# A change to a kernel

A Trainium2 kernel in raw Bass. Each change is traced through the code before it is run; then its result is given, and at the end why.

## The inputs

From the reference program:

~~~python
D_MODEL = 1024
BATCH = 1
SEQ = 512
DEPTH = 1
GRID_W = 64
HEAD_DIM = 64
NA_HEADS = 8
NA_WIN_H = 8
NA_WIN_W = 16
GQA_HEADS = 8
GQA_KV_HEADS = 2
Q_BLOCK = 128
ROPE_THETA = 10000.0
PEER_HEADS = 8
PEER_NKEYS = 128
PEER_EXPERTS = PEER_NKEYS * PEER_NKEYS
PEER_QDIM = 256
PEER_HALF = PEER_QDIM // 2
PEER_TOPK = 16
PEER_CHUNK = 128
EPS = 1e-6
NA_WIDTH = NA_HEADS * HEAD_DIM
GQA_Q_WIDTH = GQA_HEADS * HEAD_DIM
GQA_KV_WIDTH = GQA_KV_HEADS * HEAD_DIM
IN_SPLITS = (NA_WIDTH, NA_WIDTH, NA_WIDTH, GQA_Q_WIDTH, GQA_KV_WIDTH, GQA_KV_WIDTH, D_MODEL, D_MODEL)
IN_WIDTH = sum(IN_SPLITS)
IN_SPLIT_POINTS = tuple(int(p) for p in np.cumsum(IN_SPLITS)[:-1])
PLE_DIM = 256
D_MIX_SSD = D_MODEL
D_MIX_CONV = D_MODEL
D_MIX = D_MIX_SSD + D_MIX_CONV
SSD_HEAD_DIM = 64
SSD_HEADS = D_MIX_SSD // SSD_HEAD_DIM
SSD_GROUPS = 2
HEADS_PER_GROUP = SSD_HEADS // SSD_GROUPS
D_STATE = 64
SSD_CONV_W = 4
CHUNK = 128
SSD_CONV_DIM = D_MIX_SSD + 2 * SSD_GROUPS * D_STATE
SC_CONV_W = 3
def setup_inputs(seed=0):
    out = dict(first_inputs(seed))
    for name, value in second_inputs(seed + 1).items():
        if name != "x":
            out[name + "_2"] = value
    return out
def setup_inputs(seed=0):
    import zlib
    import numpy as np
    out = dict(_drawn_inputs(seed))
    spreads = {}
    factors = {'gqa_q_norm_g': 3.447, 'gqa_k_norm_g': 3.252, 'ssd_conv_b_2': 3.496, 'd_skip_2': 2.843}
    for name, (base, spread) in spreads.items():
        noise = np.random.default_rng([zlib.crc32(name.encode()), seed]).standard_normal(out[name].shape)
        drawn = base * np.exp(spread * noise) if base else spread * noise
        out[name] = jnp.asarray(drawn.astype(out[name].dtype))
    for name, factor in factors.items():
        out[name] = (out[name] * factor).astype(out[name].dtype)
    return out
~~~

## The kernel

This version passes the check below. Parts that the changes do not touch are left out, as marked.

~~~python
from contextlib import ExitStack
import numpy as np
import concourse.bass as bass
from concourse import mybir
F32 = mybir.dt.float32
F32R = mybir.dt.float32r
U32 = mybir.dt.uint32
BF16 = mybir.dt.bfloat16
ALU = mybir.AluOpType
ACT = mybir.ActivationFunctionType
AX = mybir.AxisListType.X
P = 128
SEQ = 512
TT = SEQ // P
D = 1024
KT = D // P
EPS = 1e-6
GRID_W = 64
# ... lines 19 to 24 left out
KEY0 = (0, P // 2, P + P // 2, SEQ - KEYS)
ROPE_THETA = 10000.0
PK = 128
# ... lines 28 to 30 left out
SLOTS = PH * TOPK
GT = TT - 1
# ... lines 33 to 59 left out
B_MERGE = 5
B_OUT = B_MERGE + KT
B_PQ = B_OUT + 2
# ... lines 63 to 66 left out
WIN = 2048
# ... lines 68 to 89 left out
def by_col(ap):
    return ap.rearrange("p (r c) -> p c r", c=GRID_W)
def col_rows(ap):
    return ap.rearrange("p (c r) -> p c r", r=SEQ // GRID_W)
def mid(ap, n):
    return ap.unsqueeze(1).broadcast_to([ap.shape[0], n, ap.shape[1]])
class Core:
    def __init__(self, nc, ctx, t):
        self.nc, self.t = nc, t
        sb = lambda name, shape, dt=F32: ctx.enter_context(nc.sbuf_tensor(name, shape, dt))
        self.X = sb("x_res", [P, TT, D])
        self.XT = sb("XT", [P, KT, SEQ])
        self.tab = sb("tab_sb", [P, NTAB])
        self.cols = sb("cols_sb", [P, NCOL])
        self.rows = sb("rows_sb", [P, NROW])
        self.ss = sb("ss", [P, TT])
        self.ms = sb("ms", [P, TT])
        self.rn = sb("rn", [P, TT])
        self.half = sb("half", [P, 48])
        self.bank = [ctx.enter_context(nc.psum_tensor(f"bank{i}", [P, 512], F32)) for i in range(8)]
        self.w_loaded = [ctx.enter_context(nc.semaphore(f"w_loaded{i}")) for i in range(RING)]
        self.ur = sb("ur", [P, 2, KT * P])
        self.ar = sb("ar", [P, 2, SEQ])
        self.squared, self.meaned, self.rooted, self.scaled, self.turned, self.out_a, self.out_d = signals(
            nc, ctx, "squared meaned rooted scaled turned out_a out_d")
# ... lines 115 to 117 left out
        self.xhi, self.xlo, self.whi, self.wlo, self.stored = signals(nc, ctx, "x_hi x_lo w_hi w_lo o_stored")
# ... lines 119 to 121 left out
    def ring(self, ctx, name):
        self.W = ctx.enter_context(self.nc.sbuf_tensor(name, [P, RING, WBLK], F32))
    def w(self, b, n, cols=P):
        return self.W[:, b % RING, 0:n].rearrange("p (k c) -> p k c", c=cols)
    def load_w(self, sp, b):
        sp.dma_start(self.W[:, b % RING, :], self.t["w_stream"][b]).then_inc(self.w_loaded[b % RING], 16)
    def link(self, dve, ins):
        self.steps += 1
        ins.then_inc(self.step, 1)
        dve.wait_ge(self.step, self.steps)
    def wait_w(self, pe, b):
        pe.wait_ge(self.w_loaded[b % RING], 16 * (b // RING + 1))
def signals(nc, ctx, names):
    return [ctx.enter_context(nc.semaphore(n)) for n in names.split()]
N_FIRST, N_EXPERTS, N_FINAL, N_PRE, N_POST = range(5)
def norm_sums(act, c, src, junk, made=None, at=0):
    for tt in range(TT):
        if made is not None:
            act.wait_ge(made, at + tt + 1)
        act.activation(junk[:, tt], src[:, tt], ACT.Square, accum_out=c.ss[:, tt:tt + 1]).then_inc(c.squared, 1)
def norm_rsqrt(pool, c, n):
    pool.wait_ge(c.squared, (n + 1) * TT)
# ... lines 144 to 157 stand in the diff
ROWS_X, ROWS_BIAS, ROWS_V, ROWS_RAW = (0,) * RAW, (1, 1, 1, 1), (5, 5, 1, 1), tuple(PK // RAW + n for n in (5, 5, 1, 1))
def transposes_pe(pe, c, src, n):
    pe.wait_ge(c.scaled, SCALED[n])
    for kt in range(KT):
        if kt >= 4 and n in HALVES:
            pe.wait_ge(c.xlo, HALVES[n] + kt - 3)
        elif kt >= 4:
            pe.wait_ge(c.out_d if kt % 2 else c.out_a, OUT[n] + kt // 2 - 1)
        for tt in range(TT):
            mm = pe.transpose(c.bank[kt % 4][:, tt * P:(tt + 1) * P], src[:, tt, kt * P:(kt + 1) * P], c.ident)
        mm.then_inc(c.turned, 1)
def transposed_pe(pe, c, n):
    pe.wait_ge(c.out_a, OUT[n] + KT // 2)
    pe.wait_ge(c.out_d, OUT[n] + KT // 2)
def gains_act(act, c, col, n):
    for kt in range(0, KT, 2):
        act.wait_ge(c.turned, n * KT + kt + 1)
        act.activation(c.XT[:, kt], c.bank[kt % 4][:], ACT.Copy, scale=1.0 if col is None else c.cols[:, col + kt:col + kt + 1]).then_inc(c.out_a, 1)
def gains_dve(dve, c, col, n):
    for kt in range(1, KT, 2):
        dve.wait_ge(c.turned, n * KT + kt + 1)
        gain = 1.0 if col is None else c.cols[:, col + kt:col + kt + 1]
        dve.tensor_scalar(c.XT[:, kt], c.bank[kt % 4][:], gain, None, ALU.mult).then_inc(c.out_d, 1)
def halves_act(act, c, col, n, Xh):
    for kt in range(KT):
        act.wait_ge(c.turned, n * KT + kt + 1)
        act.activation(Xh[:, kt], c.bank[kt % 4][:], ACT.Copy, scale=c.cols[:, col + kt:col + kt + 1]).then_inc(c.xhi, 1)
def halves_dve(dve, c, col, n, Xh, Xl):
    for kt in range(KT):
        dve.wait_ge(c.xhi, HALVES[n] + kt + 1)
        dve.scalar_tensor_tensor(out=Xl[:, kt], in0=c.bank[kt % 4][:], scalar=c.cols[:, col + kt:col + kt + 1],
                                 in1=Xh[:, kt].bitcast(F32), op0=ALU.mult, op1=ALU.subtract).then_inc(c.xlo, 1)
def phase_project(c, a):
    nc, t = c.nc, c.t
    with ExitStack() as ctx:
        HN = a.y
        Xh, Xl = c.Xh, c.Xl
        Wh = [ctx.enter_context(nc.sbuf_tensor(f"Ih{i}", [P, IN_PIECE], F32R)) for i in range(3)]
        Wl = [ctx.enter_context(nc.sbuf_tensor(f"Il{i}", [P, IN_PIECE], F32R)) for i in range(3)]
# ... lines 197 to 201 left out
        (grp, grp_a, grp_d, set0, hsum, hroot, roped, rturn, rout, rout_d, va_kept, pieced) = signals(
            nc, ctx, "grp grp_a grp_d set0 hsum hroot roped rturn rout rout_d va_kept pieced")
# ... lines 204 to 209 left out
        ends = {i: b for i, (b, part) in enumerate(IN_PIECES) if i + 1 == N or IN_PIECES[i + 1][0] != b}
        def piece(i):
            b, part = IN_PIECES[i]
            return c.W[:, b % RING, part * IN_PIECE:(part + 1) * IN_PIECE]
        def bank(g):
            return c.bank[4 * (1 - g // 4 % 2) + g % 4]
        def project_out(g, copy, sem):
# ... lines 217 to 225 left out
            elif g < 16:
                copy(col_rows(a.kT[:, i]), by_col(src[:]), 1.0).then_inc(sem, 1)
            else:
                copy(col_rows(a.qz[0:64, 2 * i]), by_col(src[0:64, :]), DH ** -0.5)
                copy(col_rows(a.qz[64:128, 2 * i + 1]), by_col(src[64:128, :]), DH ** -0.5).then_inc(sem, 1)
        @block.sync
        def _(sp):
            for tt in range(TT):
                sp.dma_start(c.X[:, tt], t["x"][tt * P:(tt + 1) * P, :]).then_inc(c.row_in[tt], 16)
            for to, name in ((c.tab, "tab"), (c.cols, "cols"), (c.rows, "rows")):
# ... lines 236 to 238 left out
            for b in range(5):
                sp.wait_ge(grp, 4 * (b + 1))
# ... lines 241 to 246 left out
        def _(act):
            copy = lambda o, i, s: act.activation(o, i, ACT.Copy, scale=s)
            def hi(i):
                c.wait_w(act, IN_PIECES[i][0])
                if i - 3 in ends:
                    act.wait_ge(grp, 4 * (ends[i - 3] + 1))
                elif i >= 3:
                    act.wait_ge(pieced, i - 2 - IN_PIECES[i - 3][0])
                act.activation(Wh[i % 3][:], piece(i), ACT.Copy).then_inc(c.whi, 1)
            def out(b):
                for g in range(4 * b, 4 * b + 4, 2 if b in (B_QB, B_KVB, B_QA) else 1):
                    act.wait_ge(grp, g + 1)
# ... lines 259 to 263 left out
            for tt in range(TT):
                act.wait_ge(c.row_in[tt], 16)
                act.activation(HN[:, tt], c.X[:, tt], ACT.Square, accum_out=c.ss[:, tt:tt + 1]).then_inc(c.squared, 1)
            for i in range(3):
                hi(i)
            act.wait_ge(c.const_in, CONST_FIRST)
            halves_act(act, c, C_G1, T_FIRST, Xh)
            for i in range(3, N):
                hi(i)
                if i - 3 in ends:
                    out(ends[i - 3])
                if i == TURN + 3:
                    for h in range(0, HEADS, 2):
                        act.wait_ge(rturn, h + 1)
                        act.activation(a.qzb[:, h], c.bank[h % 4][:], ACT.Copy, scale=DH ** -0.5).then_inc(rout, 1)
                    act.wait_ge(rturn, HEADS + 1)
                    act.activation(a.kTb, c.bank[HEADS % 4][:], ACT.Copy).then_inc(rout, 1)
# ... lines 281 to 294 left out
        def _(dve):
            def lo(i):
                dve.wait_ge(c.whi, i + 1)
                dve.tensor_tensor(Wl[i % 3][:], piece(i), Wh[i % 3][:].bitcast(F32), ALU.subtract).then_inc(c.wlo, 1)
            def out(b):
                for g in range(4 * b + 1, 4 * b + 4, 2):
                    dve.wait_ge(grp, g + 1)
# ... lines 302 to 306 left out
            for tt in range(TT):
                dve.wait_ge(c.row_in[tt], 16)
                dve.tensor_scalar(HN[:, tt], c.X[:, tt], c.rn[:, tt:tt + 1], None, ALU.mult).then_inc(c.scaled, 1)
# ... lines 310 to 312 left out
            halves_dve(dve, c, C_G1, T_FIRST, Xh, Xl)
# ... lines 314 to 333 left out
            link(dve.tensor_tensor(QK, S1, mid(c.rows[:, R_GQK:R_GQK + ATT_W + P], TT), ALU.mult))
# ... lines 335 to 347 left out
            for tt in range(TT):
                for n0 in range(KV_HEADS):
                    o = qpad[:, tt, 4 * n0:4 * n0 + 4, 64 * n0:64 * n0 + 64]
                    cut = slice(256 * n0, 256 * n0 + 256)
# ... lines 352 to 366 left out
        def _(pe):
            pe.wait_ge(c.const_in, CONST_FIRST)
            transposes_pe(pe, c, HN, T_FIRST)
            def products(i):
                b, part = IN_PIECES[i]
                width = 256 if b == B_KVB else 512
                ks = IN_PIECE // width
                pe.wait_ge(c.wlo, i + 1)
                if b == 0:
                    pe.wait_ge(c.xlo, S_PROJECT + ks * (part + 1))
                for n in range(4):
                    g = 4 * b + n
                    if part == 0:
# ... lines 380 to 383 left out
                    for k2 in range(ks):
                        k = part * ks + k2
                        first, last = k == 0, k == KT - 1
                        if b in (B_KA, B_QA):
                            cut = slice(k2 * 512 + n * P, k2 * 512 + (n + 1) * P)
                            wh, wl, ps = Wh[i % 3][:, cut], Wl[i % 3][:, cut], bank(g)[:]
                            pe.matmul(ps, wh, Xh[:, k], start=first, stop=False)
                            pe.matmul(ps, wh, Xl[:, k], start=False, stop=False)
                            mm = pe.matmul(ps, wl, Xh[:, k], start=False, stop=last)
                        else:
                            cut = slice(k2 * width, (k2 + 1) * width)
                            wh, wl, ps = Wh[i % 3][:, cut], Wl[i % 3][:, cut], bank(g)[:, 0:width]
                            xh = Xh[:, k, n * P:(n + 1) * P]
                            pe.matmul(ps, xh, wh, start=first, stop=False)
                            pe.matmul(ps, xh, wl, start=False, stop=False)
                            mm = pe.matmul(ps, Xl[:, k, n * P:(n + 1) * P], wh, start=False, stop=last)
                    if i in ends:
                        mm.then_inc(grp, 1)
# ... lines 402 to 415 left out
def phase_attend(c, a):
# ... lines 417 to 419 left out
    with ExitStack() as ctx:
        Pr = c.XT[:, 0:PR]
        PT = c.XT[:, PR:2 * PR].rearrange("p a (t w) -> p a t w", w=P)
# ... lines 423 to 425 left out
        mx = ctx.enter_context(nc.sbuf_tensor("mx", [P, UNITS], F32))
# ... lines 427 to 429 left out
        scored, maxed, negated, expd, turned, pt_a, pt_d, weighed, inverted, y_out, v_placed = signals(
# ... lines 431 to 434 left out
        def _(sp):
            rows = t["va"].rearrange("(r c) d -> c r d", c=GRID_W)
            for at in range(2 * TT - 1):
                sp.dma_start(vp[at], rows[at * 8:at * 8 + 16]).then_inc(v_placed, 16)
# ... lines 439 to 444 left out
        def width(u):
            return SEQ if u < HEADS * TT else KEYS
# ... lines 447 to 449 left out
        def _(pe):
            for i in range(UNITS + 3):
# ... lines 452 to 462 left out
                if 0 <= u < UNITS:
# ... lines 464 to 468 left out
                    mm.then_inc(turned, 1)
# ... lines 470 to 487 left out
        def _(dve):
            for i in range(UNITS + 4):
                u = i - 3
                if 0 <= u < UNITS and u % 2:
                    dve.wait_ge(turned, u + 1)
# ... lines 493 to 495 left out
                if i < UNITS:
# ... lines 497 to 499 left out
                    if h < HEADS:
                        if q == 0:
                            dve.wait_ge(c.row_in[h % 2], 16 * (ROWS_BIAS[h % 2] + h // 2 + 1))
                        dve.wait_ge(turned, i - PR + 1)
# ... lines 504 to 510 left out
                if u >= 0 and u % TT == TT - 1:
                    at = u // TT
                    h, cut = head(at), slice(TT * at, TT * (at + 1))
                    dve.wait_ge(expd, TT * (at + 1))
                    dve.reciprocal(ri[:, cut], rs[:, cut]).then_inc(inverted, 1)
                    dve.wait_ge(inverted, at + 1)
                    dve.wait_ge(weighed, TT * (at + 1))
                    dve.tensor_tensor(a.y[:, :, h * DH:(h + 1) * DH], psY[at % 2][:, 0:TT * DH].rearrange("p (t w) -> p t w", w=DH),
                                      bc(ri[:, cut], DH), ALU.mult).then_inc(y_out, 1)
        @block.scalar
        def _(act):
            for i in range(UNITS + 3):
                u = i - 3
                if 0 <= u < UNITS and u % 2 == 0:
                    act.wait_ge(turned, u + 1)
                    if u >= PR:
                        act.wait_ge(weighed, u - PR + 1)
                    act.activation(PT[:, u % PR].rearrange("p a b -> p (a b)")[:, 0:width(u)], psT[u % 3][:, 0:width(u)], ACT.Copy).then_inc(pt_a, 1)
                if i < UNITS:
                    act.wait_ge(negated, i + 1)
                    if PR <= i < HEADS * TT:
                        act.wait_ge(turned, i - PR + 1)
                    src = psS[i % 3][:] if i < HEADS * TT else Pr[:, i % PR, 0:KEYS]
                    act.activation(Pr[:, i % PR, 0:width(i)], src, ACT.Exp, bias=nm[:, i:i + 1], accum_out=rs[:, i:i + 1]).then_inc(expd, 1)
def phase_merge(c, a, gat):
# ... lines 536 to 542 stand in the diff
        Wh = [sb(f"Ph{i}", [P, PIECE], F32R) for i in range(2)]
        Wl = [sb(f"Pl{i}", [P, PIECE], F32R) for i in range(2)]
# ... lines 545 to 563 stand in the diff
            act.activation(Wh[i % 2][:], src, ACT.Copy).then_inc(c.whi, 1)
        def lo(dve, i):
            dve.wait_ge(c.whi, W_MERGE + i + 1)
            dve.tensor_tensor(Wl[i % 2][:], piece(i)[1], Wh[i % 2][:].bitcast(F32), ALU.subtract).then_inc(c.wlo, 1)
        @block.sync
        def _(sp):
            sp.dma_start(gat.x[:], c.t["norm2"]).then_inc(c.const_in, 16)
            for b in range(5, B_PQ):
                if b < B_OUT:
                    sp.wait_ge(grp, 4 * (b - B_MERGE + 1))
                else:
                    sp.wait_ge(c.wlo, W_MERGE + GP + OP * (b - B_OUT + 1))
                c.load_w(sp, b + RING)
        @block.tensor
        def _(pe):
# ... lines 579 to 609 stand in the diff
                for part in range(OP):
                    i = GP + nh * OP + part
                    pe.wait_ge(c.wlo, W_MERGE + i + 1)
                    for tt in range(TT):
                        tok, ps = slice(tt * P, (tt + 1) * P), c.bank[4 * nh + tt][:]
                        for k2 in range(KT // OP):
                            k, cut = part * (KT // OP) + k2, slice(k2 * 512, (k2 + 1) * 512)
                            pe.matmul(ps, Xh[:, k, tok], Wh[i % 2][:, cut], start=k == 0, stop=False)
                            pe.matmul(ps, Xh[:, k, tok], Wl[i % 2][:, cut], start=False, stop=False)
                            mm = pe.matmul(ps, Xl[:, k, tok], Wh[i % 2][:, cut], start=False, stop=k == KT - 1)
# ... lines 620 to 642 stand in the diff
                hi(act, i)
            act.wait_ge(c.xlo, S_MERGED + KT)
            norm_sums(act, c, c.X, junk, added, TT)
            halves_act(act, c, C_G2, T_EXPERTS, Xh)
        @block.gpsimd
        def _(pool):
            norm_rsqrt(pool, c, N_EXPERTS)
        @block.vector
        def _(dve):
            def lo_merged(k):
                dve.wait_ge(c.xhi, S_MERGED + k + 1)
# ... lines 654 to 666 stand in the diff
                for j in range(2):
                    dve.wait_ge(grp, 4 * m + 3 + j)
                    dve.wait_ge(gated, 2 * m + j + 1)
# ... lines 670 to 675 stand in the diff
                    lo(dve, i)
                for tt in range(TT):
                    dve.wait_ge(xg, nh * OG + OP + tt)
                    xs = c.X[:, tt, nh * 512:(nh + 1) * 512]
# ... lines 680 to 690 stand in the diff
        i0, i1, i2, self.hied, self.loed, self.done, self.gelud, k0, k1, t0, t1 = signals(
            c.nc, ctx, "u_in0 u_in1 u_in2 u_hi u_lo u_done u_gelud ue_kept0 ue_kept1 ue_tabled0 ue_tabled1")
        self.u_in, self.kept, self.tabled = (i0, i1, i2), (k0, k1), (t0, t1)
        third = c.XT[:, 0:2].rearrange("p a b -> p (a b)")
        self.raw = [x.rearrange("p (k e) -> p k e", e=P) for x in (c.ur[:, 0], c.ur[:, 1], third)]
    def buffers(self, ctx, name):
        made = [ctx.enter_context(self.c.nc.sbuf_tensor(f"{name}{i}", [P, KT, P], F32R)) for i in range(4)]
        self.Uh, self.Ul = made[0:2], made[2:4]
    def table_done(self, eng):
        for half in range(2):
            eng.wait_ge(self.tabled[half], TABLED)
    def load(self, sp, n):
        if n < PK:
            if n >= 3:
                sp.wait_ge(self.loed, n - 2)
            sp.dma_start(self.raw[n % 3], self.c.t["u"][n]).then_inc(self.u_in[n % 3], 16)
    def turn(self, sp, n):
        self.load(sp, n + 3)
        sp.wait_ge(self.gelud, n + 1)
        sp.dma_start(self.c.t["early"][n], self.c.ar[:, n % 2, 0:DN]).then_inc(self.kept[n % 2], 16)
    def hi(self, act, n, end=PK):
        if n < end:
            act.wait_ge(self.u_in[n % 3], 16 * (n // 3 + 1))
            if n >= 2:
                act.wait_ge(self.done, n - 1)
            act.activation(self.Uh[n % 2][:], self.raw[n % 3], ACT.Copy).then_inc(self.hied, 1)
    def lo(self, dve, n):
        if n < PK:
            dve.wait_ge(self.hied, n + 1)
            dve.tensor_tensor(self.Ul[n % 2][:], self.raw[n % 3], self.Uh[n % 2][:].bitcast(F32), ALU.subtract).then_inc(self.loed, 1)
    def products(self, pe, n, bank, part=0, parts=1):
        c, r = self.c, n % 2
        if part == 0:
# ... lines 724 to 727 left out
        for k in range(part * KT // parts, (part + 1) * KT // parts):
            pe.matmul(ps, h[:, k], c.Xh[:, k, 0:DN], start=k == 0, stop=False)
            pe.matmul(ps, h[:, k], c.Xl[:, k, 0:DN], start=False, stop=False)
            mm = pe.matmul(ps, l[:, k], c.Xh[:, k, 0:DN], start=False, stop=k == KT - 1)
        if part == parts - 1:
            mm.then_inc(self.done, 1)
    def gelu(self, act, n, bank):
# ... lines 735 to 739 left out
        self.hi(act, n + 2, EARLY)
class Gathered:
    def __init__(self, c, ctx):
        sb = lambda name, shape, dt=F32: ctx.enter_context(c.nc.sbuf_tensor(name, shape, dt))
# ... lines 744 to 748 left out
        self.rows, self.ready, self.gelud, self.gated, self.used = signals(c.nc, ctx, "ga_rows ga_ready ga_gelud ga_gated ga_used")
        self.landed = signals(c.nc, ctx, " ".join(f"ga_in{i}" for i in range(RG)))
    def buffers(self, *rows):
        self.ring = rows
# ... lines 753 to 768 left out
def phase_query(c, SC):
    nc = c.nc
    NQ = 2 * PH
    with ExitStack() as ctx:
        sb = lambda name, shape, dt=F32: ctx.enter_context(nc.sbuf_tensor(name, shape, dt))
        Xh, Xl = c.Xh, c.Xl
        Wh = [sb(f"Qh{i}", [P, KT, P], F32R) for i in range(2)]
        Wl = [sb(f"Ql{i}", [P, KT, P], F32R) for i in range(2)]
        keys = sb("keys_sb", [P, NQ, PK])
        qT = sb("qT", [P, 2, SEQ])
# ... lines 779 to 789 left out
        def _(sp):
            sp.dma_start(keys[:], c.t["keys"]).then_inc(c.const_in, 16)
            b = B_PQ
            sp.wait_ge(c.wlo, W_QUERY + 4)
            c.load_w(sp, b + RING)
        @block.tensor
        def _(pe):
            for g in range(NQ + 1):
                if g < NQ:
                    pe.wait_ge(c.wlo, W_QUERY + g + 1)
                    if g >= 4:
                        pe.wait_ge(qd if g % 2 else qa, g // 2 - 1)
                    h, l, ps = Wh[g % 2], Wl[g % 2], c.bank[g % 4][:]
                    for k in range(KT):
                        pe.matmul(ps, h[:, k], Xh[:, k], start=k == 0, stop=False)
                        pe.matmul(ps, h[:, k], Xl[:, k], start=False, stop=False)
                        mm = pe.matmul(ps, l[:, k], Xh[:, k], start=False, stop=k == KT - 1)
# ... lines 807 to 814 left out
                for tt in range(TT):
                    cut = slice(tt * P, (tt + 1) * P)
# ... lines 817 to 819 left out
        def _(act):
            copy = lambda o, i: act.activation(o, i, ACT.Copy)
            def hi(g):
                if g < NQ:
                    c.wait_w(act, B_PQ + g // 4)
                    if g >= 2:
                        act.wait_ge(qg, g - 1)
                    act.activation(Wh[g % 2][:], piece(g), ACT.Copy).then_inc(c.whi, 1)
            hi(0)
            hi(1)
            for g in range(NQ + 2):
                hi(g + 2)
# ... lines 832 to 837 left out
        def _(dve):
            def lo(g):
                if g < NQ:
                    dve.wait_ge(c.whi, W_QUERY + g + 1)
                    dve.tensor_tensor(Wl[g % 2][:], piece(g), Wh[g % 2][:].bitcast(F32), ALU.subtract).then_inc(c.wlo, 1)
# ... lines 843 to 851 left out
def phase_table(c, ijg, early, SC, gat):
# ... lines 853 to 861 left out
    with ExitStack() as ctx:
# ... lines 863 to 872 left out
        def view(n, w=None, dt=F32):
# ... lines 874 to 876 left out
            return x if w is None else x.rearrange("p (a b) -> p a b", b=w)
# ... lines 878 to 887 left out
        sgt = SC[:, GT].rearrange("p a b -> p (a b)")
        rows = c.XT[:, 2:].rearrange("p (r j) t -> p r (j t)", j=2)
        gat.buffers(*(rows[:, i] for i in range(3)), sgt[:, 0:D], sgt[:, D:2 * D])
# ... lines 891 to 893 left out
        part = S2.bitcast(U32).rearrange("p (n s) -> p n s", s=SLOTS)
# ... lines 895 to 917 left out
        def _(sp):
# ... lines 919 to 921 left out
            def store(quarter):
                sp.wait_ge(copied, 2 * QSL * (quarter + 1))
                for j in range(PIECES):
                    cut = slice(j * PK // PIECES, (j + 1) * PK // PIECES)
                    quads = slice(j * PK // PIECES // Q_BLK, (j + 1) * PK // PIECES // Q_BLK)
# ... lines 927 to 941 left out
        def _(pool):
            pool.memset(ones, 1).then_inc(onesd, 1)
            pool.wait_ge(gat.ready, 1)
            for s in range(DOTS_TABLE):
                gat.fetch(pool, s)
# ... lines 947 to 982 left out
        def _(act):
# ... lines 984 to 989 left out
            def turned(n):
                tt = n - 1
                act.wait_ge(t3, n)
                act.activation(ijg[:, :, tt * P:(tt + 1) * P], c.bank[4][:, 0:3 * P].rearrange("p (a b) -> p a b", b=P), ACT.Copy).then_inc(t3o, 1)
            def weigh(j):
                act.wait_ge(hot_made, 2 * j + 2)
                for k in range(ON_ACT):
                    one = hot[0][j % 2][:, k]
                    last = act.activation(one, one, ACT.Copy, scale=ijg[:, 2, j * S + k:j * S + k + 1])
                last.then_inc(weighed_a, 1)
            def slices(tt, e):
                weigh(tt * NSL)
                for s in range(NSL):
# ... lines 1003 to 1008 left out
                    for q in range(2):
# ... lines 1010 to 1012 left out
                        act.activation(o, c.bank[2 * (s % 2) + q][:].rearrange("p (k i) -> p i k", k=Q), ACT.Copy).then_inc(copied, 1)
                    if s % (NSL // E_SLICES) == NSL // E_SLICES - 1:
                        early.gelu(act, e + s * E_SLICES // NSL, EB)
                        if s == NSL // 2 - 1 and tt < DT - 1:
                            turned(tt + 2)
# ... lines 1018 to 1022 left out
            early.hi(act, 0)
            early.hi(act, 1)
# ... lines 1025 to 1027 left out
            turned(1)
# ... lines 1029 to 1035 left out
        def _(dve):
            count = {"dot": 0, "lo": 0}
            def fill(dots, los):
                while count["dot"] < dots or count["lo"] < los:
# ... lines 1040 to 1042 left out
                    if count["dot"] < dots:
                        gat.dot(dve, count["dot"])
                        count["dot"] += 1
            def link(ins, then=None):
                c.steps += 1
                ins.then_inc(c.step, 1)
                if then is not None:
                    then()
                dve.wait_ge(c.step, c.steps)
            def gates(n):
# ... lines 1053 to 1055 left out
                gate = gat.gate[:] if n == 0 else out3[:, 2]
                dve.tensor_tensor(gate.rearrange("p (h k) -> p h k", h=PH), b16, bc(gs[:, 1], TOPK), ALU.mult).then_inc(chosen, 1)
                dve.wait_ge(chosen, n + 1)
            def choose(n, e):
# ... lines 1060 to 1066 left out
                tt = (GT, *range(DT))[n]
# ... lines 1068 to 1123 left out
                dve.tensor_tensor(b16, b16, bc(gs[:, 0], TOPK), ALU.subtract).then_inc(gdiff, 1)
# ... lines 1125 to 1160 left out
                if n == 0:
                    dve.scalar_tensor_tensor(out=gat.idx[:], in0=out3[:, 0], scalar=float(PK), in1=out3[:, 1], op0=ALU.mult, op1=ALU.add).then_inc(gat.ready, 1)
# ... lines 1163 to 1181 left out
            dve.wait_ge(gat.rows, 1)
# ... lines 1183 to 1192 left out
def phase_experts(c, early, gat):
# ... lines 1194 to 1202 left out
    with ExitStack() as ctx:
        sb = lambda name, shape, dt=F32: ctx.enter_context(nc.sbuf_tensor(name, shape, dt))
# ... lines 1205 to 1292 left out
        def _(act):
# ... lines 1294 to 1300 left out
            def hi_v(q):
                if q < PK:
# ... lines 1303 to 1305 left out
                    act.activation(Vh[q % RV][:], Vr[q % RR][:], ACT.Copy).then_inc(v_hi, 1)
            def hi_h(q):
                if q < PK:
# ... lines 1309 to 1311 left out
                    act.activation(Hh[q % RV][:], A[q % RA][:], ACT.Copy).then_inc(h_hi, 1)
# ... lines 1313 to 1322 left out
            for p in range(PK):
# ... lines 1324 to 1327 left out
                if p == turn + 1:
                    act.wait_ge(gat.used, SLOTS)
                    act.activation(gat.hid[:], gat.hid[:], ACT.Gelu).then_inc(gat.gelud, 1)
        @block.vector
        def _(dve):
# ... lines 1333 to 1344 left out
            def lo_v(q):
                if q < PK:
# ... lines 1347 to 1349 left out
                    dve.tensor_tensor(Vl[q % RV][:], Vr[q % RR][:], Vh[q % RV][:].bitcast(F32), ALU.subtract).then_inc(v_lo, 1)
            def lo_h(q):
                if q < PK:
                    dve.wait_ge(h_hi, q + 1)
                    dve.tensor_tensor(Hl[q % RV][:], A[q % RA][:], Hh[q % RV][:].bitcast(F32), ALU.subtract).then_inc(h_lo, 1)
# ... lines 1355 to 1367 left out
            for p in range(PK):
# ... lines 1369 to 1376 left out
                if p == turn + 2:
                    dve.wait_ge(gat.gelud, 1)
                    dve.wait_ge(cleared, 1)
                    dve.tensor_tensor(gat.hid[:], gat.hid[:], gat.gate[:], ALU.mult).then_inc(gat.gated, 1)
                    dve.wait_ge(gat.gated, 1)
# ... lines 1382 to 1384 left out
            dve.wait_ge(gat.used, 2 * SLOTS)
# ... lines 1386 to 1401 left out
def phase_between(c, raw, Xh, Xl):
    nc, t = c.nc, c.t
    with ExitStack() as ctx:
# ... lines 1405 to 1425 left out
        def _(dve):
            dve.wait_ge(c.rooted, N_FINAL + 1)
            for tt in range(TT):
                dve.tensor_scalar(c.X[:, tt], c.X[:, tt], c.rn[:, tt:tt + 1], None, ALU.mult).then_inc(xnorm, 1)
            dve.wait_ge(c.const_in, CONST_FINAL)
            for tt in range(TT):
                dve.wait_ge(xnorm, tt + 1)
                dve.tensor_tensor(c.X[:, tt], c.X[:, tt], nf[:], ALU.mult).then_inc(xready, 1)
            dve.wait_ge(c.rooted, N_PRE + 1)
            dve.wait_ge(xready, TT)
            for tt in range(TT):
                dve.tensor_scalar(HN[:, tt], c.X[:, tt], c.rn[:, tt:tt + 1], None, ALU.mult).then_inc(c.scaled, 1)
# ... lines 1438 to 1443 left out
        sb = lambda name, shape: ctx.enter_context(nc.sbuf_tensor(name, shape, F32))
# ... lines 1445 to 1451 left out
def phase_mixer_in(c, m_, raw, Xh, Xl):
    nc = c.nc
    with ExitStack() as ctx:
        sb = lambda name, shape, dt=F32: ctx.enter_context(nc.sbuf_tensor(name, shape, dt))
        Wh = [sb(f"Wh{i}", [P, WIN], F32R) for i in range(2)]
        Wl = [sb(f"Wl{i}", [P, WIN], F32R) for i in range(2)]
# ... lines 1458 to 1464 left out
        zero, grp, padded, convd, silud, dto, c_out, z_out, vdone, aexp, sexp, sln, sstep = signals(
# ... lines 1466 to 1476 left out
        def _(sp):
            for b in range(RAW, NI):
                sp.wait_ge(c.wlo, W_PRE + b - RAW + 1)
# ... lines 1480 to 1485 left out
        def _(pe):
# ... lines 1487 to 1495 left out
            def w(b, stride, at, n):
                return lambda k: tuple(x[b % 2][:, k * stride + at:k * stride + at + n] for x in (Wh, Wl))
            for n in range(NX):
                pe.wait_ge(c.wlo, W_PRE + n // 2 + 1)
                if n >= 4:
                    pe.wait_ge(padded, n - 3)
                group(c.bank[n % 4][:], w(n // 2, 2 * P, n % 2 * P, P), x_all).then_inc(grp, 1)
            pe.wait_ge(c.wlo, W_PRE + I_DT + 1)
            for tt in range(TT):
                mm = group(c.bank[7][:, tt * SH:(tt + 1) * SH], x_tok(tt), w(I_DT, SH, 0, SH))
            mm.then_inc(grp, 1)
            for n in range(NZ):
                b, tt = I_Z + n // TT, n % TT
                pe.wait_ge(c.wlo, W_PRE + b + 1)
                if n >= 3:
                    pe.wait_ge(z_out, n - 2)
                group(c.bank[4 + n % 3][:, 0:ZC], x_tok(tt), w(b, ZC, 0, ZC)).then_inc(grp, 1)
            pe.wait_ge(padded, NX)
            for m in range(KT):
# ... lines 1515 to 1520 left out
                for j in range(4):
                    b = I_SC + 2 * m + j // 2
                    pe.wait_ge(c.wlo, W_PRE + b + 1)
                    group(c.bank[4 * (m % 2) + j][:], w(b, P, j % 2 * KT * P, P), x_all).then_inc(grp, 1)
        @block.scalar
        def _(act):
            def hi(b):
                if b < NI:
                    raw.wait(act, b)
                    if b >= 2:
                        act.wait_ge(grp, done(b - 2))
                    act.activation(Wh[b % 2][:], raw.slot[b % RAW], ACT.Copy).then_inc(c.whi, 1)
# ... lines 1533 to 1537 left out
            for n in range(NX):
                if n % 2 == 0:
                    hi(n // 2 + 1)
                act.wait_ge(grp, n + 1)
                if n >= 2:
                    act.wait_ge(convd, n - 1)
                act.activation(pad[:, n % 2, CONV_W - 1:], c.bank[n % 4][:], ACT.Copy).then_inc(padded, 1)
# ... lines 1545 to 1549 left out
            act.activation(aneg, c.rows[:, R_ALOG:R_ALOG + SH], ACT.Exp).then_inc(aexp, 1)
# ... lines 1551 to 1553 left out
            for n in range(NZ):
# ... lines 1555 to 1557 left out
                act.wait_ge(grp, G_Z + n + 1)
                act.activation(m_.zs[:, tt, (n // TT) * ZC:(n // TT + 1) * ZC], c.bank[4 + n % 3][:, 0:ZC], ACT.Silu).then_inc(z_out, 1)
            for m in range(KT):
                bk = c.bank[4 * (m % 2):4 * (m % 2) + 4]
                hi(I_SC + 2 * m + 1)
                act.wait_ge(grp, G_SC + 4 * m + 1)
                if m >= 2:
                    act.wait_ge(vdone, m - 1)
                act.activation(cs[:, m % 2], bk[0][:], ACT.Copy).then_inc(c_out, 1)
                hi(I_SC + 2 * m + 2)
                act.wait_ge(grp, G_SC + 4 * m + 4)
                act.activation(zz[:, m % 2], bk[3][:], ACT.Silu).then_inc(z_out, 1)
        @block.vector
        def _(dve):
            link = lambda ins: c.link(dve, ins)
            def lo(b):
                if b < NI:
                    dve.wait_ge(c.whi, W_PRE + b + 1)
                    dve.tensor_tensor(Wl[b % 2][:], raw.slot[b % RAW], Wh[b % 2][:].bitcast(F32), ALU.subtract).then_inc(c.wlo, 1)
# ... lines 1577 to 1592 left out
            dve.wait_ge(grp, G_DT + 1)
# ... lines 1594 to 1619 left out
            for m in range(KT):
                bk = c.bank[4 * (m % 2):4 * (m % 2) + 4]
                lo(I_SC + 2 * m + 1)
                dve.wait_ge(grp, G_SC + 4 * m + 2)
# ... lines 1624 to 1631 left out
                dve.wait_ge(grp, G_SC + 4 * m + 3)
# ... lines 1633 to 1635 left out
def phase_scan(c, m_):
# ... lines 1637 to 1639 left out
    with ExitStack() as ctx:
        sb = lambda name, shape: ctx.enter_context(nc.sbuf_tensor(name, shape, F32))
# ... lines 1642 to 1663 left out
        yT = lambda kt: m_.xs[:].rearrange("p t d -> p (t d)")[:, kt * SEQ:(kt + 1) * SEQ]
# ... lines 1665 to 1706 left out
        def _(pe):
# ... lines 1708 to 1712 left out
            for cc in range(TT):
# ... lines 1714 to 1718 left out
                mm.then_inc(turned, 1)
# ... lines 1720 to 1722 left out
            def decays(v):
                cc, g = divmod(v, SG)
                rows, tok = slice(64 * g, 64 * g + 64), slice(cc * P, (cc + 1) * P)
# ... lines 1726 to 1743 left out
            for v in range(UN):
                cc, g = divmod(v, SG)
                rows, tok = slice(64 * g, 64 * g + 64), slice(cc * P, (cc + 1) * P)
# ... lines 1747 to 1751 left out
                if cc >= 1:
                    pe.wait_ge(stv, cc)
                    pe.matmul(c.bank[4][:], CT[rows, tok], st[rows, :], start=True, stop=True).then_inc(offd, 1)
# ... lines 1755 to 1760 left out
                if cc + 1 < TT:
                    pe.matmul(c.bank[5][rows, :], bt[:, cc, rows], xdd[:, cc % 2, g * GW:(g + 1) * GW], start=True, stop=True).then_inc(stg, 1)
            for kt in range(KT):
                if kt == 0:
                    pe.wait_ge(yn, TT)
                if kt >= 4:
                    pe.wait_ge(c.out_d if kt % 2 else c.out_a, OUT[T_SCAN] + kt // 2 - 1)
                for tt in range(TT):
                    mm = pe.transpose(c.bank[kt % 4][:, tt * P:(tt + 1) * P], y[:, tt, kt * P:(kt + 1) * P], c.ident)
                mm.then_inc(c.turned, 1)
        @block.scalar
        def _(act):
# ... lines 1773 to 1776 left out
            for cc in range(TT):
                act.wait_ge(turned, cc + 1)
                act.activation(m_.xs[:, cc, 0:512], c.bank[0][:], ACT.Copy).then_inc(x_out, 1)
                act.activation(bt[:, cc], c.bank[2][:, 0:P], ACT.Copy).then_inc(x_out, 1)
            for i in range(UN + 2):
# ... lines 1782 to 1789 left out
                if 1 <= i <= UN:
                    nh, tt = divmod(i - 1, TT)
                    act.wait_ge(halfd, i)
                    act.activation(m_.mx[:, tt, nh * 512:(nh + 1) * 512], c.bank[6 + (i - 1) % 2][:], ACT.Copy).then_inc(half_out, 1)
            for kt in range(0, KT, 2):
                act.wait_ge(c.turned, T_SCAN * KT + kt + 1)
                act.activation(yT(kt), c.bank[kt % 4][:], ACT.Copy).then_inc(c.out_a, 1)
        @block.vector
        def _(dve):
# ... lines 1799 to 1802 left out
            dve.tensor_tensor(dst[:], acs[:, 1], acs[:, 0], ALU.subtract).then_inc(decs, 1)
            for cc in range(TT):
                dve.wait_ge(turned, cc + 1)
# ... lines 1806 to 1854 left out
            for kt in range(1, KT, 2):
                dve.wait_ge(c.turned, T_SCAN * KT + kt + 1)
                dve.tensor_copy(yT(kt), c.bank[kt % 4][:]).then_inc(c.out_d, 1)
def phase_mixer_out(c, m_):
    nc, t = c.nc, c.t
    with ExitStack() as ctx:
# ... lines 1861 to 1863 left out
        (in0, grp, out0, s1, s2, pg, gg, gsig, xo) = signals(
            nc, ctx, "o_in0 o_grp o_out o_s1 o_s2 o_pg o_gg o_gsig o_xo")
        block = ctx.enter_context(nc.Block())
        yssdT = m_.xs[:].rearrange("p t d -> p (t d)").rearrange("p (k s) -> p k s", k=KT)
        MX, junk = m_.mx, m_.zs
        GR = 2 * TT
        @block.sync
        def _(sp):
            sp.dma_start(pT[:], t["pT"]).then_inc(in0, 16)
            sp.dma_start(npost[:], t["norm_post"]).then_inc(c.const_in, 16)
            for nh in range(2):
                sp.wait_ge(grp, TT * (nh + 1))
                c.load_w(sp, B_GATE + nh)
            out = t["out"].rearrange("(t p) d -> p t d", p=P)
            for g in range(GR):
                nh, tt = divmod(g, TT)
                sp.wait_ge(xo, g + 1)
                sp.dma_start(out[:, tt, nh * 512:(nh + 1) * 512], c.X[:, tt, nh * 512:(nh + 1) * 512]).then_inc(c.stored, 16)
            sp.wait_ge(c.stored, 16 * GR)
        @block.tensor
        def _(pe):
            for nh in range(2):
# ... lines 1886 to 1888 left out
                for tt in range(TT):
                    for k in range(KT):
                        mm = pe.matmul(c.bank[4 * nh + tt][:], yssdT[:, k, tt * P:(tt + 1) * P], w[:, k], start=k == 0, stop=k == KT - 1)
                    mm.then_inc(grp, 1)
# ... lines 1893 to 1933 left out
        def _(dve):
            for g in range(GR):
                nh, tt = divmod(g, TT)
                mx = MX[:, tt, nh * 512:(nh + 1) * 512]
                dve.wait_ge(grp, g + 1)
# ... lines 1939 to 1941 left out
            for tt in range(TT):
                dve.tensor_scalar(MX[:, tt], MX[:, tt], c.rn[:, tt:tt + 1], None, ALU.mult).then_inc(s1, 1)
# ... lines 1944 to 1946 left out
            for tt in range(TT):
                dve.wait_ge(s2, tt + 1)
                dve.tensor_tensor(c.X[:, tt], c.X[:, tt], MX[:, tt], ALU.add).then_inc(c.scaled, 1)
# ... lines 1950 to 1961 left out
        sb = lambda name, shape: ctx.enter_context(c.nc.sbuf_tensor(name, shape, F32))
# ... lines 1963 to 1969 left out
def build(nc, t, upto=99):
    with ExitStack() as ctx:
        c = Core(nc, ctx, t)
        with ExitStack() as tmp:
            c.Xh, c.Xl = (tmp.enter_context(nc.sbuf_tensor(n, [P, KT, SEQ], F32R)) for n in ("XH", "XL"))
            gat = Gathered(c, tmp)
# ... lines 1976 to 2010 left out
        if upto < 10:
            dumped = ctx.enter_context(nc.semaphore("dumped"))
            with nc.Block() as block:
                @block.sync
                def _(sp):
                    sp.dma_start(t["out"].rearrange("(t p) d -> p t d", p=P), c.X[:] if upto != 1 else c.XT[:].rearrange("p a b -> p (a b)").rearrange("p (t d) -> p t d", t=TT)).then_inc(dumped, 16)
# ... lines 2017 to 2020 left out
def _tables():
# ... lines 2022 to 2028 left out
    for s, pos in enumerate((tok // GRID_W, tok % GRID_W)):
        ang = pos.astype(np.float32)[:, None] * inv[None, :]
        co, si = np.cos(ang).astype(np.float32), np.sin(ang).astype(np.float32)
        for f in range(2):
            at = s * 2 * nf + f * nf
            for tt in range(TT):
                rows = slice(tt * P, (tt + 1) * P)
# ... lines 2036 to 2038 left out
def _bias(rpb):
    rows = SEQ // GRID_W
# ... lines 2041 to 2064 left out
    cut = lambda a, n: slice(a, a + n)
# ... lines 2066 to 2106 left out
def kernel(**inputs):
# ... lines 2108 to 2115 left out
    tensors["va"] = nc.dram_tensor("va_rows", (SEQ, ATT_W), F32).ap()
# ... lines 2117 to 2122 left out
~~~

## The check

Each version is built for the chip and then run in the instruction-level simulator with its race detector on. The run must end, and the outputs must be finite and agree with the reference within bounds. A version can fail by a data race, a semaphore race, a deadlock, NaN or inf, wrong values, a read of memory that it has not written, or a refusal by the build. The simulator fills memory that was never written with NaN and refuses most reads of bytes that still belong to an earlier tile. The race detector takes semaphore waits and drains, with what follows from them, as order. Queue order serves between TensorE's matmuls and transposes, except in the row-tile case below; on another engine it does not order a compute instruction's write after an earlier compute instruction's read, whatever the distance. It also counts as data races, when nothing orders them, two engines on one PSUM bank and 32-partition quadrant, reads included; two matmuls from different row tiles of one tiling mode into one bank and quadrant; and two Pool instructions in which different Q7 cores both read or both write the same 16 partitions, the cores being counted from each operand's start partition. A wait on an engine's compute instruction covers its earlier compute instructions. Most reads of SBUF or PSUM bytes last written under another tensor's name are refused, padding included.

## Change 1, to the kernel above

~~~diff
--- before.py
+++ after.py
@@ -144,14 +144,14 @@
     pool.tensor_scalar(c.ms[:], c.ss[:], 1.0 / D, EPS, ALU.mult, ALU.add).then_inc(c.meaned, 1)
     pool.wait_ge(c.meaned, n + 1)
     pool.tensor_tensor(c.rn[:], c.ms[:], c.half[:, 0:TT], ALU.pow).then_inc(c.rooted, 1)
-S_PROJECT, S_MERGED, S_EXPERTS, S_PRE = (KT * i for i in range(4))
+S_PROJECT, S_TURNED, S_MERGED, S_EXPERTS, S_PRE = (KT * i for i in range(5))
 IN_PIECE = 512
 IN_PIECES = [(b, part) for b in range(5) for part in range(4 if b == B_KVB else 8)]
 W_MERGE = len(IN_PIECES)
-W_QUERY = W_MERGE + 2 * KT + 2 * 4
+W_QUERY = W_MERGE + 3 * KT + 2 * 4
 W_PRE = W_QUERY + 2 * PH
 T_FIRST, T_MERGE, T_EXPERTS, T_PRE, T_SCAN, T_POST = range(6)
-OUT = {T_MERGE: 0, T_SCAN: KT // 2, T_POST: KT}
+OUT = {T_SCAN: 0, T_POST: KT // 2}
 HALVES = {T_FIRST: S_PROJECT, T_EXPERTS: S_EXPERTS, T_PRE: S_PRE}
 SCALED = {T_FIRST: TT, T_EXPERTS: 2 * TT, T_PRE: 3 * TT, T_POST: 4 * TT}
 CONST_FIRST, CONST_GAIN2, CONST_KEYS, CONST_FINAL, CONST_SSD, CONST_POST = 48, 64, 80, 96, 112, 128
@@ -536,7 +536,9 @@
     nc = c.nc
     with ExitStack() as ctx:
         sb = lambda name, shape, dt=F32: ctx.enter_context(nc.sbuf_tensor(name, shape, dt))
-        yT, mT = sb("yT", [P, KT, SEQ]), sb("mT", [P, KT, SEQ])
+        yh, yl = (sb(n, [P, KT, SEQ], F32R) for n in ("yTh", "yTl"))
+        mT_rows = a.y
+        mT = a.y[:].rearrange("p t d -> p (t d)").rearrange("p (k s) -> p k s", s=SEQ)
         sg = c.ur[:].rearrange("p r (j t) -> p r j t", j=2)
         Xh, Xl = c.Xh, c.Xl
         PIECE = KT * P
@@ -545,19 +547,22 @@
         (grp, gated, halfd, merged, xg, added) = signals(
             nc, ctx, "m_grp gated halved merged x_grp x_added")
         block = ctx.enter_context(nc.Block())
-        GP = 2 * KT
+        GP = 3 * KT
         OP = 4
         OG = OP - 1 + TT
-        yT_as_rows = yT[:].rearrange("p a b -> p (a b)").rearrange("p (t d) -> p t d", t=TT)
-        junk = mT[:].rearrange("p a b -> p (a b)").rearrange("p (t d) -> p t d", t=TT)
+        junk = c.XT[:].rearrange("p a b -> p (a b)").rearrange("p (t d) -> p t d", t=TT)
+        def turned(y, kt, dt=None):
+            o, i = y[:, kt], c.bank[4 + kt % 4][:]
+            o = o if dt is None else o.bitcast(dt)
+            return (by_col(o), col_rows(i)) if kt < 4 else (o, i)
         def piece(i):
-            b, part = (B_MERGE + i // 2, i % 2) if i < GP else (B_OUT + (i - GP) // OP, (i - GP) % OP)
+            b, part = (B_MERGE + i // 3, i % 3) if i < GP else (B_OUT + (i - GP) // OP, (i - GP) % OP)
             return b, c.W[:, b % RING, part * PIECE:(part + 1) * PIECE]
         def hi(act, i):
             b, src = piece(i)
             c.wait_w(act, b)
             if 2 <= i < GP + 2:
-                act.wait_ge(grp, 4 * ((i - 2) // 2) + i % 2 + 1)
+                act.wait_ge(grp, 4 * ((i - 2) // 3) + (1, 2, 4)[(i - 2) % 3])
             elif i >= GP + 2:
                 nh, part = divmod(i - 2 - GP, OP)
                 act.wait_ge(xg, nh * OG + (OG if part == OP - 1 else part + 1))
@@ -579,31 +584,35 @@
             def turn_y():
                 for kt in range(KT):
                     if kt >= 4:
-                        pe.wait_ge(c.out_d if kt % 2 else c.out_a, OUT[T_MERGE] + kt // 2 - 1)
+                        pe.wait_ge(c.xlo, S_TURNED + kt - 3)
                     for tt in range(TT):
                         mm = pe.transpose(c.bank[4 + kt % 4][:, tt * P:(tt + 1) * P], a.y[:, tt, kt * P:(kt + 1) * P], c.ident)
                     mm.then_inc(c.turned, 1)
-                transposed_pe(pe, c, T_MERGE)
             for m in range(KT):
                 bk = c.bank[4 * (m % 2):4 * (m % 2) + 4]
-                w = c.w(B_MERGE + m, 24 * P)
                 if m >= 2:
                     pe.wait_ge(gated, 2 * (m - 1))
                     pe.wait_ge(halfd, 2 * (m - 1))
                 for j in range(2):
-                    pe.wait_ge(c.wlo, W_MERGE + 2 * m + j + 1)
+                    i = 3 * m + j
+                    pe.wait_ge(c.wlo, W_MERGE + i + 1)
                     for k in range(KT):
                         cut = slice(k * P, (k + 1) * P)
-                        pe.matmul(bk[j][:], Wh[j][:, cut], Xh[:, k], start=k == 0, stop=False)
-                        pe.matmul(bk[j][:], Wh[j][:, cut], Xl[:, k], start=False, stop=False)
-                        mm = pe.matmul(bk[j][:], Wl[j][:, cut], Xh[:, k], start=False, stop=k == KT - 1)
+                        pe.matmul(bk[j][:], Wh[i % 2][:, cut], Xh[:, k], start=k == 0, stop=False)
+                        pe.matmul(bk[j][:], Wh[i % 2][:, cut], Xl[:, k], start=False, stop=False)
+                        mm = pe.matmul(bk[j][:], Wl[i % 2][:, cut], Xh[:, k], start=False, stop=k == KT - 1)
                     mm.then_inc(grp, 1)
                 if m == 0:
                     turn_y()
-                c.wait_w(pe, B_MERGE + m)
+                i = 3 * m + 2
+                pe.wait_ge(c.wlo, W_MERGE + i + 1)
                 for j in range(2):
-                    for k in range(4):
-                        mm = pe.matmul(bk[2 + j][:], w[:, 2 * KT + 4 * j + k], yT[:, 4 * j + k], start=k == 0, stop=k == 3)
+                    pe.wait_ge(c.xlo, S_TURNED + 4 * (j + 1))
+                    for k in range(4 * j, 4 * j + 4):
+                        cut = slice(k * P, (k + 1) * P)
+                        pe.matmul(bk[2 + j][:], Wh[i % 2][:, cut], yh[:, k], start=k % 4 == 0, stop=False)
+                        pe.matmul(bk[2 + j][:], Wh[i % 2][:, cut], yl[:, k], start=False, stop=False)
+                        mm = pe.matmul(bk[2 + j][:], Wl[i % 2][:, cut], yh[:, k], start=False, stop=k % 4 == 3)
                     mm.then_inc(grp, 1)
             pe.wait_ge(c.xlo, S_MERGED + KT)
             for nh in range(2):
@@ -620,23 +629,27 @@
                         if part == OP - 1 or tt == TT - 1:
                             mm.then_inc(xg, 1)
             pe.wait_ge(added, 2 * TT)
-            transposes_pe(pe, c, yT_as_rows, T_EXPERTS)
+            transposes_pe(pe, c, mT_rows, T_EXPERTS)
         @block.scalar
         def _(act):
             hi(act, 0)
             hi(act, 1)
-            for kt in range(0, KT, 2):
+            for kt in range(KT):
                 act.wait_ge(c.turned, T_MERGE * KT + kt + 1)
-                o, i = (by_col(yT[:, kt]), col_rows(c.bank[4 + kt % 4][:])) if kt < 4 else (yT[:, kt], c.bank[4 + kt % 4][:])
-                act.activation(o, i, ACT.Copy).then_inc(c.out_a, 1)
+                o, i = turned(yh, kt)
+                act.activation(o, i, ACT.Copy).then_inc(c.xhi, 1)
             for m in range(KT):
                 for j in range(2):
                     act.wait_ge(grp, 4 * m + j + 1)
                     if m >= 2:
                         act.wait_ge(merged, m - 1)
                     act.activation(sg[:, m % 2, j], c.bank[4 * (m % 2) + j][:], ACT.Sigmoid).then_inc(gated, 1)
-                    hi(act, 2 * m + 2 + j)
+                    hi(act, 3 * m + 2 + j)
+                if m < KT - 1:
+                    hi(act, 3 * m + 4)
             for k in range(KT):
+                if k == KT - 1:
+                    hi(act, GP + 1)
                 act.wait_ge(merged, k + 1)
                 act.activation(Xh[:, k], mT[:, k], ACT.Copy).then_inc(c.xhi, 1)
             for i in range(GP + 2, GP + 2 * OP):
@@ -654,13 +667,13 @@
                 dve.tensor_tensor(Xl[:, k], mT[:, k], Xh[:, k].bitcast(F32), ALU.subtract).then_inc(c.xlo, 1)
             lo(dve, 0)
             lo(dve, 1)
-            for kt in range(1, KT, 2):
-                dve.wait_ge(c.turned, T_MERGE * KT + kt + 1)
-                o, i = (by_col(yT[:, kt]), col_rows(c.bank[4 + kt % 4][:])) if kt < 4 else (yT[:, kt], c.bank[4 + kt % 4][:])
-                dve.tensor_copy(o, i).then_inc(c.out_d, 1)
+            for kt in range(KT):
+                dve.wait_ge(c.xhi, S_TURNED + kt + 1)
+                (o, i), (y_hi, _) = turned(yl, kt), turned(yh, kt, F32)
+                dve.tensor_tensor(o, i, y_hi, ALU.subtract).then_inc(c.xlo, 1)
             for m in range(KT):
-                lo(dve, 2 * m + 2)
-                lo(dve, 2 * m + 3)
+                lo(dve, 3 * m + 2)
+                lo(dve, 3 * m + 3)
                 if m == KT - 1:
                     for k in range(m):
                         lo_merged(k)
@@ -670,6 +683,7 @@
                     dve.tensor_tensor(sg[:, m % 2, j], c.bank[4 * (m % 2) + 2 + j][:], sg[:, m % 2, j], ALU.mult).then_inc(halfd, 1)
                 dve.wait_ge(halfd, 2 * (m + 1))
                 dve.tensor_tensor(mT[:, m], sg[:, m % 2, 0], sg[:, m % 2, 1], ALU.add).then_inc(merged, 1)
+                lo(dve, 3 * m + 4)
             lo_merged(KT - 1)
             for nh in range(2):
                 for i in range(GP + 2, GP + OP + 2) if nh == 0 else range(GP + OP + 2, GP + 2 * OP):
@@ -680,11 +694,11 @@
                     dve.tensor_tensor(xs, c.bank[4 * nh + tt][:], xs, ALU.add).then_inc(added, 1)
             dve.wait_ge(c.rooted, N_EXPERTS + 1)
             for tt in range(TT):
-                dve.tensor_scalar(yT_as_rows[:, tt], c.X[:, tt], c.rn[:, tt:tt + 1], None, ALU.mult).then_inc(c.scaled, 1)
+                dve.tensor_scalar(mT_rows[:, tt], c.X[:, tt], c.rn[:, tt:tt + 1], None, ALU.mult).then_inc(c.scaled, 1)
             halves_dve(dve, c, C_G2, T_EXPERTS, Xh, Xl)
             dve.wait_ge(c.const_in, CONST_GAIN2)
             dve.wait_ge(c.scaled, SCALED[T_EXPERTS])
-            dve.tensor_tensor(gat.x[:], yT_as_rows[:, GT], gat.x[:], ALU.mult).then_inc(gat.rows, 1)
+            dve.tensor_tensor(gat.x[:], mT_rows[:, GT], gat.x[:], ALU.mult).then_inc(gat.rows, 1)
 class Early:
     def __init__(self, c, ctx):
         self.c = c
~~~

### Trace

1. Inventory, in diff order.
 - Constants: S_TURNED is inserted into the xhi/xlo counts. W_QUERY grows by KT. OUT loses T_MERGE.
 - Buffers: F32R yh, yl replace F32 yT, mT. mT and mT_rows become views of a.y, and junk a view of c.XT.
 - Helpers: GP = 24, a `turned` helper appears, piece uses thirds, and hi's grp wait uses (1, 2, 4).
 - PE: turn_y waits on xlo, transposed_pe is dropped, Wh/Wl go by i % 2, and the third piece is multiplied in split form.
 - ACT: it makes every yh, and calls to hi are re-indexed.
 - DVE: it makes every yl, an extra lo(3m+4) appears, and the norm output goes to mT_rows.

2. Counts. IN_PIECES holds 4·8 + 4 = 36. The merge makes 24 + 8 = 32 pieces, so W_QUERY = 36 + 24 + 8 = 68, which agrees. xhi and xlo run project 0..8, turned 8..16, merged 16..24, experts 24..32, pre from 32. Each phase's loop adds 8, which matches S_TURNED = 8, S_MERGED = 16, S_EXPERTS = 24, S_PRE = 32. Under the old table T_MERGE started out_a/out_d at 0 and T_SCAN at 4, so the merge was the only user in between. With its increments gone, T_SCAN: 0 and T_POST: 4 fit.

3. Weight layout. The old code used `w[:, 2 * KT + 4 * j + k]`, column block 16 + 4j + k of 128. Piece part 2 starts at 2·1024 = 16·128, and `cut` takes block k in 4j..4j+3. These are the same columns. yh[:, k] is the matching operand.

4. Are the split buffers reused too early? hi(i) waits for the group that read piece i − 2.
 - hi(2): 0 + 1 = 1. hi(3): 2. hi(4): 4. hi(5): 5.
 - Middle, hi(13): i − 2 = 11 = 3·3 + 2, so 16.
 - Last, hi(24): 22 gives 30. hi(25): 23 gives 32.
 PE increments at j = 0, j = 1, then twice in the third piece, so 4m + 1, 4m + 2, 4m + 4 are exactly the last readers. lo follows through whi, so Wl is covered too.

5. Can SP overwrite raw weights still being split? It waits `grp, 4 * (b - B_MERGE + 1)`. That count needs PE's third piece, hence wlo ≥ 36 + 3m + 3, hence all three lo's of the block, each behind its hi. Closed by `pe.wait_ge(c.wlo, W_MERGE + i + 1)`.

6. Deadlock at the start. PE needs wlo 37 and 38: hi(0), hi(1), lo(0), lo(1) come first. turn_y then runs. For kt = 4 it waits xlo ≥ 9, which DVE gives after kt = 0 once xhi ≥ 9. ACT's loop needs only `turned` 9..16. Afterwards ACT does sigmoid 0, hi(2), sigmoid 1, hi(3), hi(4) at grp 4. DVE does lo(2), lo(3), the products, then lo(4). PE's grp 3 and 4 need wlo 39 and xlo 12, 16, all reached before hi(4) is required.

7. Middle and end. At m = 1 PE takes pieces 3, 4, 5; lo(4) comes after DVE's m = 0 products, which need only grp 4 and gated 2. At m = 6 ACT's hi(22) waits grp 28, and DVE's lo(22) closes its m = 6. At m = 7 ACT makes hi(23) at 29 and hi(24) at 30. DVE does lo(23), lo(24), then lo_merged(0..6), which need xhi up to 23. ACT supplies these for k = 0..6 from merged ≤ 7, already reached after m = 6. ACT then runs hi(25) at grp 32, which PE reaches with lo(23). DVE sets merged 8, does lo(25), then lo_merged(7); ACT's k = 7 follows hi(25). No cycle, and each piece appears once in order.

8. Banks. turn_y fills banks 4-7. ACT reads bank 4 + kt % 4, and DVE reads it only after `dve.wait_ge(c.xhi, S_TURNED + kt + 1)`, so the two never meet. Reuse at kt ≥ 4 waits for the lo of kt − 4. Does dropping transposed_pe leave m = 1 free to write bank 4 early? PE has passed xlo ≥ 16 at j = 1 of m = 0, so all eight reads are complete. Later reuse keeps gated and halfd. The output banks wait for xlo 24.

9. Accumulation. For each j, k % 4 == 0 starts the first of the three matmuls and k % 4 == 3 stops the last. bk[2] and bk[3] are separate banks, so one start clears no other group's bits; the Trainium skill's PSUM page gives the clear as one bank × quadrants.

10. Does mT in a.y destroy y before it is transposed? mT[:, 0] covers flat columns 0..511 of a.y. Its write follows DVE's wait on grp 4, which PE issues after turn_y; the TensorE page states that matmuls complete in program order. All transposes have therefore read. KT·SEQ = 4096 = TT·D, so the view fits, under the same tensor's name.

11. Does the norm write to mT_rows race with mT reads? ACT's and DVE's reads end in xhi/xlo. ACT waits `c.xlo, S_MERGED + KT` before norm_sums. squared, meaned and rooted follow, and DVE waits rooted. This semaphore chain covers DVE's own earlier reads, which queue order would not.

12. junk in c.XT: the printed merge touches XT nowhere else. Attend's Pr and PT end with its block, and Early's third raw slot cannot be loading since c.ur, its sibling, is sg here. The construction calls in build are left out. junk is only written, in disjoint quarters.

13. Xh overwritten at k = 0: ACT has passed grp 30, so every gate matmul reading Xh/Xl is finished. The third piece of m = 7 reads yh and yl only. DVE's Xl writes follow xhi.

14. Operands. `turned` for kt < 4 gives [128, 64, 8] for output, PSUM input and the bitcast y_hi alike; for kt ≥ 4 all are [128, 512]. DVE has one PSUM and one SBUF input, and 4-byte SBUF output. The matmuls take F32R on both sides, each produced by an F32R write. yh + yl take the same 32 KiB per partition as yT + mT. The dropped low·low product is dropped in the gate groups too and is tiny.

15. Weighing. No fault was found. The riskiest new access is the write of mT over a.y, closed by the wait for grp 4 behind turn_y; next is bank 4 at m = 1, closed by `pe.wait_ge(c.xlo, S_TURNED + 4 * (j + 1))`. The remaining doubt is in unprinted users of XT or of the counts. The forecast is a pass.

Verdict before the run: it passes the check (chance of passing: 88 in 100).

### Result

The version passed the check. It also gave the right result on a Trainium2 chip.

## Why change 1 passed

A near version deadlocked:

~~~text
DeadlockException: Deadlock detected!
simulate(): machine quiescent with 55 timeline(s) still parked — deadlock:
  core 0 I-2498: parked on SemWait { wait: SyncWait { sync_type: semaphore, id: 119, ant_name: Some("w_lo"), wait_mode: sem_ge_imm, wait_value: Some(64), wait_reg: None }, receive_overhead_ns: 0 }
  core 0 I-3194: parked on SemWait { wait: SyncWait { sync_type: semaphore, id: 119, ant_name: Some("w_lo"), wait_mode: sem_ge_imm, wait_value: Some(62), wait_reg: None }, receive_overhead_ns: 29 }
~~~

From that version to this one:

~~~diff
--- before.py
+++ after.py
@@ -645,8 +645,10 @@
                         act.wait_ge(merged, m - 1)
                     act.activation(sg[:, m % 2, j], c.bank[4 * (m % 2) + j][:], ACT.Sigmoid).then_inc(gated, 1)
-                    if m >= 1 or j == 1:
-                        hi(act, 3 * m + 1 + j)
-                hi(act, 3 * m + 3)
+                    hi(act, 3 * m + 2 + j)
+                if m < KT - 1:
+                    hi(act, 3 * m + 4)
             for k in range(KT):
+                if k == KT - 1:
+                    hi(act, GP + 1)
                 act.wait_ge(merged, k + 1)
                 act.activation(Xh[:, k], mT[:, k], ACT.Copy).then_inc(c.xhi, 1)
@@ -671,6 +673,4 @@
                 dve.tensor_tensor(o, i, y_hi, ALU.subtract).then_inc(c.xlo, 1)
             for m in range(KT):
-                if m >= 1:
-                    lo(dve, 3 * m + 1)
                 lo(dve, 3 * m + 2)
                 lo(dve, 3 * m + 3)
@@ -684,4 +684,5 @@
                 dve.wait_ge(halfd, 2 * (m + 1))
                 dve.tensor_tensor(mT[:, m], sg[:, m % 2, 0], sg[:, m % 2, 1], ALU.add).then_inc(merged, 1)
+                lo(dve, 3 * m + 4)
             lo_merged(KT - 1)
             for nh in range(2):
~~~

The place most easily broken is the list of weight pieces. `GP = 3 * KT` gives 24 merge pieces and 8 output pieces. PE consumes them in order and waits `W_MERGE + i + 1`, so each of 0 to 31 needs exactly one `hi` and one `lo`.

In the passing version ACT makes 0 and 1, then 2 to 22 in m = 0..6 and 23, 24 in m = 7. `hi(act, GP + 1)` then makes 25, and the output loop makes 26 to 31. DVE matches this: `lo(dve, 3 * m + 4)` at m = 7 is `lo(25)`.

The near version's calls ended at 3·7 + 3 = 24, and both later loops start at `GP + 2` = 26. Piece 25 was skipped on both engines. `hi(26)` brings w_hi to 62, but `lo(26)` waits for 36 + 27 = 63, and `hi(27)` waits for xg 2, which needs PE's piece 25. w_lo stops at 61.

The message fits. The wait for 62 is PE's wait for piece 25 (likely I-3194). The wait for 64 is likely SP's `W_MERGE + GP + OP` = 36 + 24 + 4 (I-2498). The rule comes from the code: a semaphore count is reached only if every increment below it is issued.

The trace in hindsight. The forecast was right. Step 7 decided it: it carried both engines through piece 25 ("ACT then runs hi(25) at grp 32", "DVE sets merged 8, does lo(25)"), which is exactly what the near version lacked. Steps 2 and 4 supply the counts, and these recount correctly: 36, 68, and grp 30 and 32 for pieces 24 and 25. Step 12 rested on left-out lines in `build` and inferred from `c.ur` that no load into `c.XT` was running; the pass settles that doubt for the simulator, and the chip result is consistent with it. Step 15 ranked the reuse of `a.y` as riskiest, although the piece list is the risk that a run showed.

To carry over. When a change alters how many pieces a phase splits or shifts the calls that make them, list the indices each producer engine issues across prologue, loop and following loop, and check that the seam (here 24, 25, 26) has no gap before trusting the cumulative waits.
